# A change to a kernel

A Trainium2 kernel in Tile. Each change is traced through the code before it is run; then its result is given, and at the end why.

## The inputs

From the reference program:

~~~python
D_MODEL = 1024
BATCH = 1
SEQ = 256
DEPTH = 1
CONV_CH = 512
CONV_KERNEL = 31
ATTN_HEADS = 4
ATTN_HEAD_DIM = 64
ATTN_V_DIM = 2 * ATTN_HEAD_DIM
ATTN_WIDTH = ATTN_HEADS * ATTN_V_DIM
MIX_WIDTH = CONV_CH + ATTN_WIDTH
IN_COLS = 2 * CONV_CH + 3 * ATTN_WIDTH
N_EXPERTS = 32
TOP_K = 4
D_FF = D_MODEL
SWIGLU_LIMIT = 7.0
SWIGLU_ALPHA = 1.702
Q_BLOCK = 128
ROW_BLOCK = 256
N_MOD = 6
EPS = 1e-5
kernel_name = "hymba_conformer_diffattn_moe_adaln"
_drawn_inputs = setup_inputs
def setup_inputs(seed: int = 0) -> dict:
    key = jax.random.key(seed)
    ks = jax.random.split(key, 24)
    L, D, E = DEPTH, D_MODEL, N_EXPERTS
    n = lambda k, shape, s: jax.random.normal(k, shape, jnp.float32) * s
    return {
        "x": n(ks[0], (BATCH, SEQ, D), 1.0),
        "c": n(ks[1], (BATCH, D), 1.0),
        "w_ada": n(ks[2], (L, D, N_MOD * D), 0.5 * D ** -0.5),
        "b_ada": n(ks[3], (L, N_MOD * D), 0.02),
        "norm1_g": 1.0 + n(ks[4], (L, D), 0.02),
        "w_in": n(ks[5], (L, D, IN_COLS), D ** -0.5),
        "q_norm_g": 1.0 + n(ks[6], (L, ATTN_HEAD_DIM), 0.02),
        "k_norm_g": 1.0 + n(ks[7], (L, ATTN_HEAD_DIM), 0.02),
        "lambda_q1": n(ks[8], (L, ATTN_HEAD_DIM), 0.1),
        "lambda_k1": n(ks[9], (L, ATTN_HEAD_DIM), 0.1),
        "lambda_q2": n(ks[10], (L, ATTN_HEAD_DIM), 0.1),
        "lambda_k2": n(ks[11], (L, ATTN_HEAD_DIM), 0.1),
        "subln_g": 1.0 + n(ks[12], (L, ATTN_V_DIM), 0.02),
        "conv_w": n(ks[13], (L, CONV_KERNEL, CONV_CH), CONV_KERNEL ** -0.5),
        "conv_b": n(ks[14], (L, CONV_CH), 0.02),
        "conv_ln_g": 1.0 + n(ks[15], (L, CONV_CH), 0.02),
        "conv_ln_b": n(ks[16], (L, CONV_CH), 0.02),
        "w_out": n(ks[17], (L, MIX_WIDTH, D), MIX_WIDTH ** -0.5),
        "norm2_g": 1.0 + n(ks[18], (L, D), 0.02),
        "w_router": n(ks[19], (L, D, E), D ** -0.5),
        "b_router": n(ks[20], (L, E), 0.01),
        "w_gate_up": n(ks[21], (L, E, D, 2 * D_FF), D ** -0.5),
        "b_gate_up": n(ks[22], (L, E, 2 * D_FF), 0.02),
        "w_down": n(ks[23], (L, E, D_FF, D), D_FF ** -0.5),
        "b_down": n(jax.random.fold_in(key, 99), (L, E, D), 0.02),
    }
def setup_inputs(seed=0):
    import zlib
    import numpy as np
    out = dict(_drawn_inputs(seed))
    spreads = {}
    factors = {'norm1_g': 6.111,
     'q_norm_g': 8.0,
     'k_norm_g': 8.0,
     'lambda_q1': 3.524,
     'lambda_k1': 8.0,
     'lambda_q2': 8.0,
     'subln_g': 7.83,
     'conv_b': 8.0,
     'conv_ln_g': 8.0,
     'conv_ln_b': 8.0,
     'norm2_g': 3.878,
     'b_router': 4.593,
     'b_gate_up': 8.0,
     'b_down': 8.0}
    for name, (base, spread) in spreads.items():
        noise = np.random.default_rng([zlib.crc32(name.encode()), seed]).standard_normal(out[name].shape)
        drawn = base * np.exp(spread * noise) if base else spread * noise
        out[name] = __import__('jax').numpy.asarray(drawn.astype(out[name].dtype))
    for name, factor in factors.items():
        out[name] = (out[name] * factor).astype(out[name].dtype)
    return out
~~~

## The kernel

This version passes the check below.

~~~python
import concourse.bass as bass
import concourse.tile as tile
from concourse import mybir
F32 = mybir.dt.float32
BF = mybir.dt.bfloat16
I32 = mybir.dt.int32
AF = mybir.ActivationFunctionType
OP = mybir.AluOpType
AX = mybir.AxisListType
ET = mybir.EngineType
PSUM = bass.MemoryType.PSUM
T = 256
NT = 2
KD = 8
NE = 32
EPS = 1e-5
LAM0 = 0.2
SLOPES = [2.0 ** (-2 * (h + 1)) for h in range(4)]
PC = {}
_n = 0
for _name, _w in (("c", 8), ("n1", 8), ("n2", 8), ("bada", 48), ("cw", 124), ("cb", 4), ("lg", 4), ("lb", 4),
                  ("qg", 1), ("kg", 1), ("sg", 1), ("lam", 256), ("br", 32), ("wr", 256)):
    PC[_name] = (_n, _n + _w)
    _n += _w
NPAR = _n
def hybrid_layer(tc, xT_d, par_d, ada_d, win_d, wout_d, bgu_d, bdn_d, wgu_d, wdn_d, out_d):
    nc = tc.nc
    V, A, G, TE = nc.vector, nc.scalar, nc.gpsimd, nc.tensor
    opened = []
    def pool(**kw):
        p = tc.tile_pool(reuse_waits="tile", **kw)
        r = p.__enter__()
        opened.append((r, p))
        return r
    def close(r):
        i = [j for j, (a, _) in enumerate(opened) if a is r][0]
        opened.pop(i)[1].__exit__(None, None, None)
    cp = pool(name="keep", bufs=1, side="left")
    ringA = pool(name="ringA", bufs=12, side="left")
    mid = pool(name="mid", bufs=1, side="left")
    early = pool(name="early", bufs=1, side="right")
    xT = cp.tile([128, KD, T], F32, name="xT")
    nc.sync.dma_start(xT, xT_d)
    par = mid.tile([128, NPAR], F32, name="par")
    nc.sync.dma_start(par, par_d)
    def pc(name, i=None, j=None):
        a, b = PC[name]
        if i is None:
            return par[:, a:b]
        return par[:, a + i:a + (i + 1 if j is None else j)]
    def chunk(src, pl=None):
        t = (pl or ringA).tile([128, 2048], F32, name="w")
        nc.sync.dma_start(t, src)
        return t
    ADA, WI, WO = {}, {}, {}
    def load_ada(s, q):
        ADA[s, q] = chunk(ada_d[4 * s + q])
    for q in range(4):
        load_ada(1, q)
        load_ada(0, q)
        WI[0, q] = chunk(win_d[q])
    for w in range(3):
        for c in range(2):
            WI[1 + w, c] = chunk(win_d[4 + 2 * w + c])
    bgu = early.tile([NE, 2048], F32, name="s8")
    nc.sync.dma_start(bgu, bgu_d)
    MODS = [(s, q) for s in (4, 3, 2, 5) for q in range(4)]
    for s, q in MODS:
        load_ada(s, q)
    for i in range(2):
        WO[i] = [chunk(wout_d[i, c]) for c in range(2)]
    dgrid = mid.tile([128, 128], I32, name="dgrid")
    G.iota(dgrid, pattern=[[1, 128]], base=0, channel_multiplier=-1)
    iota = cp.tile([128, 64], F32, name="iota")
    G.iota(iota, pattern=[[1, 64]], base=1, channel_multiplier=0, allow_small_or_imprecise_dtypes=True)
    dist = early.tile([128, NT, T], F32, name="dist")
    G.iota(dist, pattern=[[-128, NT], [1, T]], base=0, channel_multiplier=-1,
           allow_small_or_imprecise_dtypes=True)
    identf = cp.tile([128, 128], F32, name="identf")
    V.tensor_scalar(identf, dgrid, 0.0, None, op0=OP.is_equal)
    onesf = mid.tile([128, 2], F32, name="onesf")
    V.memset(onesf, 1.0)
    def rms_scale(ss, n, width, tag, E=V):
        m = mid.tile([128, width], F32, name="rm" + tag)
        E.tensor_scalar(m, ss, 1.0 / n, EPS, op0=OP.mult, op1=OP.add)
        r = (cp if tag == "2" else mid).tile([128, width], F32, name="rr" + tag)
        t = mid.tile([128, width], I32, name="rsi" + tag)
        u = mid.tile([128, width], F32, name="rsu" + tag)
        E.tensor_scalar(t, m.bitcast(I32), -0.5, 1597463007.0, op0=OP.mult, op1=OP.add)
        y = t.bitcast(F32)
        if E is G:
            E.tensor_scalar(m, m, -0.5, None, op0=OP.mult)
        for i in range(3):
            E.tensor_tensor(u, y, y, OP.mult)
            o = r if i == 2 else y
            if E is G:
                E.tensor_tensor(u, u, m, OP.mult)
                E.tensor_scalar(u, u, 1.5, None, op0=OP.add)
                E.tensor_tensor(o, u, y, OP.mult)
            else:
                E.scalar_tensor_tensor(u, u, -0.5, m, op0=OP.mult, op1=OP.mult)
                E.scalar_tensor_tensor(o, u, 1.5, y, op0=OP.add, op1=OP.mult)
        return r
    ps_a = pool(name="ps_a", bufs=1, space=PSUM, side="left")
    cs = mid.tile([128, KD], F32, name="cs")
    A.activation(cs, pc("c"), AF.Sigmoid)
    V.tensor_mul(cs, cs, pc("c"))
    cst = mid.tile([128, KD, 32], F32, name="cst")
    V.memset(cst, 0.0)
    V.tensor_copy(cst[:, :, 0], cs)
    modT = cp.tile([128, 6, KD], F32, name="modT")
    PART = {}
    def mod_a(s, q):
        ga = ps_a.tile([128, 256], F32, name="ga")
        for i in range(2):
            for j in range(4):
                k = 4 * i + j
                TE.matmul(ga[32 * j:32 * j + 32], cst[:, k, :], ADA[s, q][:, k * 256:k * 256 + 256],
                          start=i == 0, stop=i == 1)
        PART[s, q] = part = early.tile([128, 256], F32, name="part", bufs=2)
        A.activation(part, ga, AF.Copy)
    def mod_b(s, q):
        pm = ps_a.tile([128, 2], F32, name="sm")
        part = PART.pop((s, q))
        for k in range(2):
            TE.matmul(pm[:, k:k + 1], part[:, k * 128:k * 128 + 128], onesf[:, 0:1], start=True, stop=True)
        V.tensor_add(modT[:, s, 2 * q:2 * q + 2], pm, pc("bada", 8 * s + 2 * q, 8 * s + 2 * q + 2))
    def spread(ps, r):
        for t in range(NT):
            TE.transpose(ps[:, t * 128:t * 128 + 128], r[:, t:t + 1].to_broadcast([128, 128]), identf)
    order = tc.manual_schedule(engines={ET.PE})
    order.__enter__()
    hT = early.tile([128, KD, T], F32, name="hT")
    sq1 = early.tile([128, KD, T], F32, name="qz")
    for q in range(4):
        A.activation(sq1[:, 2 * q:2 * q + 2], xT[:, 2 * q:2 * q + 2], AF.Square)
    sqs = early.tile([128, T], F32, name="sqs")
    V.tensor_reduce(sqs, sq1.rearrange("p k t -> p t k"), axis=AX.X, op=OP.add)
    ss1 = ps_a.tile([128, 2], F32, name="sm")
    for t in range(NT):
        TE.matmul(ss1[:, t:t + 1], sqs[:, t * 128:t * 128 + 128], onesf[:, 0:1], start=True, stop=True)
    r1 = rms_scale(ss1, 1024, NT, "1")
    ps_c = pool(name="ps_c", bufs=1, space=PSUM, side="right")
    pcv = [ps_c.tile([128, 2, T], F32, name=f"cv{j}") for j in range(4)]
    mod_a(1, 0)
    mod_b(1, 0)
    rb1 = ps_c.tile([128, T], F32, name="rb")
    spread(rb1, r1)
    a1 = mid.tile([128, KD], F32, name="a1")
    for q in range(4):
        V.tensor_mul(hT[:, 2 * q:2 * q + 2], xT[:, 2 * q:2 * q + 2], rb1[:, None, :].to_broadcast([128, 2, T]))
    def scale1(q):
        ks = slice(2 * q, 2 * q + 2)
        V.scalar_tensor_tensor(a1[:, ks], modT[:, 1, ks], 1.0, pc("n1", 2 * q, 2 * q + 2), op0=OP.add, op1=OP.mult)
    def make_h(q):
        for k in range(2 * q, 2 * q + 2):
            if k % 2:
                A.activation(hT[:, k], hT[:, k], AF.Identity, scale=a1[:, k:k + 1], bias=modT[:, 0, k:k + 1])
            else:
                V.tensor_scalar(hT[:, k], hT[:, k], a1[:, k:k + 1], modT[:, 0, k:k + 1],
                                op0=OP.mult, op1=OP.add)
    scale1(0)
    mod_a(0, 0)
    mod_b(0, 0)
    make_h(0)
    def conv_in(q, j, g):
        for kk in range(2):
            k = 2 * q + kk
            o = kk * 1024 + g * 512 + j * 128
            TE.matmul(pcv[j][:, g], WI[0, q][:, o:o + 128], hT[:, k], start=k == 0 and g == 0,
                      stop=k == KD - 1, skip_group_check=True)
    pad = early.tile([128, 4, T + 30], F32, name="pad")
    V.memset(pad[:, :, 0:15], 0.0)
    V.memset(pad[:, :, 15 + T:], 0.0)
    for q in range(4):
        for j in range(4):
            for g in range(2):
                conv_in(q, j, g)
                if q < 3:
                    if (j, g) == (1, 0):
                        mod_a(1, q + 1)
                    elif (j, g) == (2, 0):
                        mod_b(1, q + 1)
                        scale1(q + 1)
                        mod_a(0, q + 1)
                    elif (j, g) == (3, 0):
                        mod_b(0, q + 1)
                        make_h(q + 1)
            if q == 3:
                sg = early.tile([128, T], F32, name="sg", bufs=2)
                A.activation(sg, pcv[j][:, 1], AF.Sigmoid)
                V.tensor_mul(pad[:, j, 15:15 + T], pcv[j][:, 0], sg)
    identb = mid.tile([128, 128], BF, name="identb")
    V.tensor_scalar(identb, dgrid, 0.0, None, op0=OP.is_equal)
    before = mid.tile([128, 128], BF, name="before")
    V.tensor_scalar(before, dgrid, 0.0, None, op0=OP.is_gt)
    onesb = mid.tile([128, 128], BF, name="onesb")
    V.memset(onesb, 1.0)
    mean512 = early.tile([128, 128], F32, name="mean512")
    V.memset(mean512, 1.0 / 512)
    ehot = cp.tile([96, NE], BF, name="ehot")
    eh = early.tile([96, 3, NE], F32, name="eh")
    for i in range(3):
        V.tensor_scalar(eh[:, i], dgrid[:96, :NE], -32.0 * i, None, op0=OP.is_equal)
    V.tensor_add(eh[:, 0], eh[:, 0], eh[:, 1])
    V.tensor_add(ehot, eh[:, 0], eh[:, 2])
    A.activation(dist, dist, AF.Abs)
    alibi = early.tile([128, 4, NT, T], BF, name="alibi")
    for h in range(4):
        A.activation(alibi[:, h], dist, AF.Copy, scale=-SLOPES[h])
    lam = mid.tile([128, 2], F32, name="lam")
    lp = early.tile([128, 2, 64], F32, name="lp")
    for i in range(2):
        V.tensor_mul(lp[:, i], pc("lam", 128 * i, 128 * i + 64), pc("lam", 128 * i + 64, 128 * i + 128))
    V.tensor_reduce(lam, lp, axis=AX.X, op=OP.add)
    gq8 = mid.tile([128, 1], F32, name="gq8")
    V.tensor_scalar(gq8, pc("qg"), 0.125, None, op0=OP.mult)
    sg8 = mid.tile([128, 1], F32, name="sg8")
    V.tensor_scalar(sg8, pc("sg"), 1.0 - LAM0, None, op0=OP.mult)
    qz = early.tile([128, 2, 4, T], F32, name="qz")
    V.memset(qz, 0.0)
    acc = early.tile([128, 4, T], F32, name="acc")
    close(ps_c)
    A.activation(lam, lam, AF.Exp)
    nlam = mid.tile([128, 1], F32, name="nlam")
    V.tensor_sub(nlam, lam[:, 1:2], lam[:, 0:1])
    V.tensor_scalar(nlam, nlam, -LAM0, None, op0=OP.add)
    b3 = cp.tile([96, 2048], BF, name="b3")
    G.tensor_copy(b3[0:32], bgu)
    G.tensor_tensor(bgu, bgu, b3[0:32], OP.subtract)
    b3m = early.tile([NE, 2048], BF, name="osb")
    G.tensor_copy(b3m, bgu)
    G.tensor_copy(b3[32:64], b3m)
    G.tensor_tensor(bgu, bgu, b3m, OP.subtract)
    G.tensor_copy(b3[64:96], bgu)
    ps_s = pool(name="ps_s", bufs=1, space=PSUM, side="right")
    kT = early.tile([128, 4, T], F32, name="kT")
    vt = early.tile([128, NT, 512], F32, name="vt")
    mixT = mid.tile([128, KD, T], F32, name="mixT")
    pall = early.tile([128, 8, T], F32, name="s8")
    osb = early.tile([128, 8, 128], F32, name="osb")
    sso = mid.tile([128, 8], F32, name="sso")
    PQ, SQ = {}, {}
    def proj(w, t, ks=range(KD)):
        if ks[0] == 0:
            PQ[w, t] = ps_s.tile([128, 512], F32, name="pq", bufs=4)
        for k in ks:
            TE.matmul(PQ[w, t], hT[:, k, t * 128:t * 128 + 128],
                      WI[1 + w, k // 4][:, (k % 4) * 512:(k % 4) * 512 + 512], start=k == 0, stop=k == KD - 1)
    def head_squares(w, t):
        if t == 0:
            SQ[w] = mid.tile([128, NT, 8], F32, name=f"sq{w}")
        sq = early.tile([128, 512], F32, name="sqq", bufs=2)
        A.activation(sq, PQ[w, t], AF.Square)
        V.tensor_reduce(SQ[w][:, t], sq.rearrange("p (g i) -> p g i", i=64), axis=AX.X, op=OP.add)
    def head_norm(w):
        r = rms_scale(SQ[w].rearrange("p a b -> p (a b)"), 64, 16, f"q{w}", G)
        for t in range(NT):
            qn = early.tile([128, 8, 64], F32, name="qn", bufs=2)
            V.tensor_mul(qn, PQ[w, t].rearrange("p (g i) -> p g i", i=64),
                         r[:, 8 * t:8 * t + 8, None].to_broadcast([128, 8, 64]))
            PQ[w, t] = qn
    def head_turn(w, t):
        qn = PQ[w, t]
        tp = ps_s.tile([128, 4, 128], F32, name="pt", bufs=2)
        for h in range(4):
            TE.transpose(tp[:, h], qn[:, 2 * h:2 * h + 2].rearrange("p a b -> p (a b)"), identf)
        ts = slice(t * 128, t * 128 + 128)
        if w == 0:
            A.activation(qz[0:64, 0, :, ts], tp[0:64], AF.Copy, scale=gq8[0:64])
            A.activation(qz[64:128, 1, :, ts], tp[64:128], AF.Copy, scale=gq8[64:128])
        else:
            A.activation(kT[:, :, ts], tp, AF.Copy, scale=pc("kg"))
    def scores(u):
        h, t = divmod(u, 2)
        sp = ps_s.tile([128, 2, T], F32, name="pq", bufs=4)
        for c in range(2):
            TE.matmul(sp[:, c], qz[:, c, h, t * 128:t * 128 + 128], kT[:, h], start=c == 0, stop=False,
                      skip_group_check=True)
        TE.matmul(sp, identb, alibi[:, h, t, None, :].to_broadcast([128, 2, T]), start=False, stop=True,
                  skip_group_check=True)
        nm = early.tile([128, 2], F32, name="nm", bufs=2)
        V.tensor_reduce(nm, sp, axis=AX.X, op=OP.max, negate=True)
        p1 = early.tile([128, T], F32, name="p1", bufs=2)
        sm = early.tile([128, 2], F32, name="smx", bufs=2)
        for c in range(2):
            A.activation(pall[:, u] if c == 0 else p1, sp[:, c], AF.Exp, bias=nm[:, c:c + 1],
                         accum_out=sm[:, c:c + 1])
        V.reciprocal(sm, sm)
        V.tensor_mul(sm[:, 1:2], sm[:, 1:2], nlam)
        V.tensor_scalar(pall[:, u], pall[:, u], sm[:, 0:1], None, op0=OP.mult)
        V.scalar_tensor_tensor(pall[:, u], p1, sm[:, 1:2], pall[:, u], op0=OP.mult, op1=OP.add)
    PT = {}
    def turn_p(u):
        pt = ps_s.tile([128, NT, 128], F32, name="pt", bufs=2)
        for kt in range(NT):
            TE.transpose(pt[:, kt], pall[:, u, kt * 128:kt * 128 + 128], identf)
        PT[u] = early.tile([128, NT, 128], F32, name="pT", bufs=2)
        A.activation(PT[u], pt, AF.Copy)
    def attend(u):
        h = u // 2
        po = ps_s.tile([128, 512], F32, name="pq", bufs=4)[:, 0:128]
        for kt in range(NT):
            TE.matmul(po, PT[u][:, kt], vt[:, kt, h * 128:h * 128 + 128], start=kt == 0, stop=kt == NT - 1)
        V.tensor_copy(osb[:, u], po)
        ot = early.tile([128, 128], F32, name="ot", bufs=2)
        A.activation(ot, po, AF.Square, accum_out=sso[:, u:u + 1])
    todo = list(MODS)
    half_done = []
    def mods(n=1):
        for _ in range(n):
            if half_done:
                mod_b(*half_done.pop())
            elif todo:
                half_done.append(todo.pop(0))
                mod_a(*half_done[0])
    lo, hi = range(4), range(4, 8)
    for t in range(NT):
        proj(0, t)
        head_squares(0, t)
    head_norm(0)
    mods()
    proj(1, 0, lo)
    mods(2)
    proj(1, 0, hi)
    head_squares(1, 0)
    mods(2)
    head_turn(0, 0)
    head_turn(0, 1)
    proj(1, 1, lo)
    mods(2)
    proj(1, 1, hi)
    head_squares(1, 1)
    head_norm(1)
    mods(2)
    proj(2, 0, lo)
    mods(2)
    proj(2, 0, hi)
    A.activation(vt[:, 0], PQ[2, 0], AF.Copy)
    mods(2)
    head_turn(1, 0)
    head_turn(1, 1)
    for u in range(8):
        scores(u)
        if u < 4:
            proj(2, 1, range(2 * u, 2 * u + 2))
            if u == 3:
                A.activation(vt[:, 1], PQ[2, 1], AF.Copy)
        mods(2)
    turn_p(0)
    for u in range(8):
        if u < 7:
            turn_p(u + 1)
        attend(u)
    for j in range(4):
        V.tensor_scalar(acc[:, j], pad[:, j, 0:T], pc("cw", 31 * j), pc("cb", j), op0=OP.mult, op1=OP.add)
        for i in range(1, 31):
            V.scalar_tensor_tensor(acc[:, j], pad[:, j, i:i + T], pc("cw", 31 * j + i), acc[:, j],
                                   op0=OP.mult, op1=OP.add)
    mods()
    mu = ps_s.tile([128, T], F32, name="pq", bufs=4)
    for j in range(4):
        TE.matmul(mu, mean512, acc[:, j], start=j == 0, stop=j == 3)
    V.tensor_sub(acc, acc, mu[:, None, :].to_broadcast([128, 4, T]))
    sqc = early.tile([128, 4, T + 30], F32, name="pad")
    A.activation(sqc[:, :, :T], acc, AF.Square)
    ro = rms_scale(sso, 128, 8, "o")
    for u in range(8):
        V.tensor_scalar(osb[:, u], osb[:, u], ro[:, u:u + 1], None, op0=OP.mult)
    mods()
    vs = ps_s.tile([128, 2], F32, name="pq", bufs=4)
    for t in range(NT):
        for j in range(4):
            TE.matmul(vs[:, t:t + 1], sqc[:, j, t * 128:t * 128 + 128], onesf[:, 0:1], start=j == 0, stop=j == 3)
    rv = rms_scale(vs, 512, NT, "c")
    for h in range(4):
        pt = ps_s.tile([128, NT, 128], F32, name="pt", bufs=2)
        for t in range(NT):
            TE.transpose(pt[:, t], osb[:, 2 * h + t], identf)
        A.activation(mixT[:, 4 + h], pt.rearrange("p a b -> p (a b)"), AF.Copy, scale=sg8)
    mods()
    rbc = ps_s.tile([128, T], F32, name="pq", bufs=4)
    spread(rbc, rv)
    V.tensor_mul(acc, acc, rbc[:, None, :].to_broadcast([128, 4, T]))
    for j in range(4):
        A.activation(sqc[:, j, :T], acc[:, j], AF.Sigmoid, scale=pc("lg", j), bias=pc("lb", j))
        V.tensor_scalar(acc[:, j], acc[:, j], pc("lg", j), pc("lb", j), op0=OP.mult, op1=OP.add)
        V.tensor_mul(mixT[:, j], acc[:, j], sqc[:, j, :T])
    mods(16)
    close(ps_s)
    close(early)
    close(ps_a)
    ringB = pool(name="ringB", bufs=7, side="right")
    late = pool(name="late", bufs=1, side="right")
    pattern = [ringA] * 8 + [ringB] * 7 + [ringA] * 4
    counter = [0]
    def wchunk(src):
        pl = pattern[counter[0] % len(pattern)]
        counter[0] += 1
        return chunk(src, pl)
    ps_n = pool(name="ps_n", bufs=1, space=PSUM, side="left")
    ps_o = pool(name="ps_o", bufs=1, space=PSUM, side="right")
    a2 = cp.tile([128, KD], F32, name="a2")
    V.scalar_tensor_tensor(a2, modT[:, 4], 1.0, pc("n2"), op0=OP.add, op1=OP.mult)
    sh2 = modT[:, 3]
    wr = mid.tile([128, KD, NE], F32, name="wr")
    V.tensor_mul(wr, pc("wr").rearrange("p (k e) -> p k e", e=NE), a2[:, :, None].to_broadcast([128, KD, NE]))
    po4 = [ps_o.tile([128, 2, T], F32, name=f"po{i}") for i in range(4)]
    x2 = xT
    xtok = cp.tile([128, NT, 1024], F32, name="xtok")
    ss2 = ps_n.tile([128, 2], F32, name="sm")
    pl = ps_n.tile([128, NT, NE], F32, name="pl")
    S2 = {}
    def out_proj(d, i, first):
        for k in range(4):
            o = (k % 2) * 1024 + d * 128
            TE.matmul(po4[d // 2][:, d % 2], WO[i][k // 2][:, o:o + 128], mixT[:, 4 * i + k],
                      start=first and k == 0 and d % 2 == 0, stop=not first and k == 3, skip_group_check=True)
    def residual(d):
        V.scalar_tensor_tensor(x2[:, d], po4[d // 2][:, d % 2], modT[:, 2, d:d + 1], xT[:, d],
                               op0=OP.mult, op1=OP.add)
        S2[d] = late.tile([128, T], F32, name="s2", bufs=3)
        A.activation(S2[d], x2[:, d], AF.Square)
    def route(d):
        for t in range(NT):
            ts = slice(t * 128, t * 128 + 128)
            TE.matmul(pl[:, t], x2[:, d, ts], wr[:, d], start=d == 0 and t == 0, stop=d == KD - 1,
                      skip_group_check=True)
            TE.matmul(ss2[:, t:t + 1], S2[d][:, ts], onesf[:, 0:1], start=d == 0 and t == 0, stop=d == KD - 1,
                      skip_group_check=True)
    def turn_x(t, q):
        px = ps_n.tile([128, 4, 128], F32, name="px", bufs=2)
        for i in range(4):
            TE.transpose(px[:, i], x2[:, 4 * q + i, t * 128:t * 128 + 128], identf)
        A.activation(xtok[:, t, q * 512:q * 512 + 512], px.rearrange("p a b -> p (a b)"), AF.Copy)
    for d in range(KD):
        out_proj(d, 1, True)
    sb = ps_n.tile([128, NE], F32, name="px", bufs=2)
    for k in range(KD):
        TE.matmul(sb, sh2[:, k:k + 1].to_broadcast([128, 128]), pc("wr", 32 * k, 32 * k + 32),
                  start=k == 0, stop=k == KD - 1)
    rbias = mid.tile([128, NE], F32, name="rbias")
    V.tensor_add(rbias, sb, pc("br"))
    for d in range(KD):
        out_proj(d, 0, False)
        residual(d)
        if d > 0:
            route(d - 1)
        if d in (5, 7):
            turn_x((d - 5) // 2, 0)
    route(KD - 1)
    for t in range(NT):
        turn_x(t, 1)
    close(ps_o)
    r2 = rms_scale(ss2, 1024, NT, "2")
    L = mid.tile([128, NT, NE], F32, name="L")
    m8 = mid.tile([128, NT, 8], F32, name="m8")
    mk = mid.tile([128, NT, NE], F32, name="mk")
    eq = mid.tile([128, NT, NE], F32, name="eq")
    need = mid.tile([128, NT], F32, name="need")
    cum = mid.tile([128, NT, NE], F32, name="cum")
    ge = cp.tile([128, NT, NE], F32, name="ge")
    nmx = mid.tile([128, NT], F32, name="nmx")
    gs = mid.tile([128, NT], F32, name="gs")
    mkb = mid.tile([128, NT, NE], BF, name="mkb")
    for t in range(NT):
        V.scalar_tensor_tensor(L[:, t], pl[:, t], r2[:, t:t + 1], rbias, op0=OP.mult, op1=OP.add)
    for t in range(NT):
        V.max(m8[:, t], L[:, t])
    fourth = m8[:, :, 3:4].to_broadcast([128, NT, NE])
    V.tensor_tensor(eq, L, fourth, OP.is_equal)
    V.tensor_tensor(mk, L, fourth, OP.is_gt)
    V.tensor_reduce(need, mk, axis=AX.X, op=OP.add, negate=True)
    for t in range(NT):
        V.tensor_tensor_scan(cum[:, t], eq[:, t], eq[:, t], 0.0, op0=OP.add, op1=OP.max)
    V.tensor_scalar(need, need, 4.0, None, op0=OP.add)
    for t in range(NT):
        V.scalar_tensor_tensor(eq[:, t], cum[:, t], need[:, t:t + 1], eq[:, t], op0=OP.is_le, op1=OP.mult)
    V.tensor_add(mkb, mk, eq)
    pp = ps_n.tile([128, 3, NE], F32, name="px", bufs=2)
    TE.matmul(pp[:, 0], before, mkb[:, 0], start=True, stop=True)
    TE.matmul(pp[:, 1], onesb, mkb[:, 0], start=True, stop=False)
    TE.matmul(pp[:, 1], before, mkb[:, 1], start=False, stop=True)
    TE.matmul(pp[:, 2], onesb, mkb[:, 0], start=True, stop=False)
    TE.matmul(pp[:, 2], onesb, mkb[:, 1], start=False, stop=True)
    V.tensor_add(mk, mk, eq)
    pos = cp.tile([128, NT, NE], F32, name="pos")
    V.scalar_tensor_tensor(pos, pp[:, 0:2], 1.0, mk, op0=OP.add, op1=OP.mult)
    cnt = cp.tile([1, NE + 2], I32, name="cnt")
    XG, S, O, PP = {}, {}, {}, {}
    def affine(dst, src, k):
        if k % 2:
            A.activation(dst, src, AF.Identity, scale=a2[:, k:k + 1], bias=sh2[:, k:k + 1])
        else:
            V.tensor_scalar(dst, src, a2[:, k:k + 1], sh2[:, k:k + 1], op0=OP.mult, op1=OP.add)
    def hots(p, name, weight):
        hot = wk.tile([128, NT, 2, 64], F32, name=name)
        for t in range(NT):
            for i in range(2):
                e = 2 * p + i
                V.tensor_scalar(hot[:, t, i], iota, pos[:, t, e:e + 1], weight(t, e), op0=OP.is_equal, op1=OP.mult)
        return hot.rearrange("p a b c -> p a (b c)")
    def prep_hot(p):
        PP[p] = hots(p, "hot", lambda t, e: r2[:, t:t + 1])
        XG[p] = wk.tile([128, KD, 128], F32, name="xg", bufs=2)
    def prep_gather(p, q, tag="misc"):
        px = ps_e.tile([128, 4, 128], F32, name=tag)
        for i in range(4):
            k = 4 * q + i
            for t in range(NT):
                TE.matmul(px[:, i], xtok[:, t, k * 128:k * 128 + 128], PP[p][:, t], start=t == 0, stop=t == NT - 1)
        for i in range(4):
            affine(XG[p][:, 4 * q + i], px[:, i], 4 * q + i)
    def prep_s(p):
        hot = hots(p, "hotg", lambda t, e: ge[:, t, e:e + 1])
        px = ps_e.tile([128, NT, 128], F32, name="misc")
        for t in range(NT):
            TE.transpose(px[:, t], hot[:, t], identf)
        S[p] = wk.tile([128, NT, 128], F32, name="s", bufs=2)
        A.activation(S[p], px, AF.Copy)
    def scatter(p):
        for d in range(KD):
            TE.matmul(Y[d // 2][:, d % 2], O[p][:, d * 128:d * 128 + 128], S[p].rearrange("p a b -> p (a b)"),
                      start=False, stop=False, skip_group_check=True)
    def gate_up(e, xg, W, g):
        P = ps_e.tile([128, 512], F32, name=("pg", "pu")[g])
        for k in range(KD):
            for n in range(2):
                o = (k % 2) * 1024 + n * 512
                TE.matmul(P[64 * n:64 * n + 64], xg[:, k], W[k // 2][:, o:o + 512], start=k == 0, stop=False)
        for n in range(2):
            o = g * 1024 + n * 512
            TE.matmul(P[64 * n:64 * n + 64], ehot[:, e:e + 1].to_broadcast([96, 64]), b3[:, o:o + 512],
                      start=False, stop=True)
        return P
    def act_g(P, sg=None):
        gp = wk.tile([128, 512], F32, name="gp")
        V.tensor_scalar(gp, P, 7.0, None, op0=OP.min)
        if sg is None:
            sg = wk.tile([128, 512], F32, name="sg")
        A.activation(sg, gp, AF.Sigmoid, scale=1.702)
        V.tensor_mul(sg, gp, sg)
        return sg
    def act_u(P, sg):
        y = wk.tile([128, 512], F32, name="gp")
        V.tensor_scalar(y, P, -7.0, 7.0, op0=OP.max, op1=OP.min)
        V.scalar_tensor_tensor(y, y, 1.0, sg, op0=OP.add, op1=OP.mult)
        return y
    def turn(y, yT=None):
        px = ps_e.tile([128, 4, 128], F32, name="misc")
        for j in range(4):
            TE.transpose(px[:, j], y[:, j * 128:j * 128 + 128], identf)
        if yT is None:
            yT = wk.tile([128, 4, 128], F32, name="yT")
        A.activation(yT, px, AF.Copy)
        return yT
    def down(yT, W):
        P = ps_e.tile([128, 512], F32, name="pd")
        for f in range(8):
            for n in range(2):
                o = (f % 2) * 1024 + n * 512
                half, j = divmod(f, 4)
                TE.matmul(P[64 * n:64 * n + 64], yT[:, j, half * 64:half * 64 + 64], W[f // 2][:, o:o + 512],
                          start=f == 0, stop=f == 7)
        return P
    def extra_gate(e, b, W):
        hot = more1.rearrange("p (a b c) -> p a b c", a=2, b=NT)
        for t in range(NT):
            V.tensor_scalar(hot[:, 0, t], iota, 64.0 * b, pos[:, t, e:e + 1], op0=OP.add, op1=OP.is_equal)
        for t in range(NT):
            V.tensor_scalar(hot[:, 1, t], hot[:, 0, t], r2[:, t:t + 1], None, op0=OP.mult)
        px = ps_e.tile([128, KD, 64], F32, name="misc")
        for k in range(KD):
            for t in range(NT):
                TE.matmul(px[:, k], xtok[:, t, k * 128:k * 128 + 128], hot[:, 1, t], start=t == 0,
                          stop=t == NT - 1)
        xg = more2.rearrange("p (k s) -> p k s", k=KD)
        for k in range(KD):
            affine(xg[:, k], px[:, k], k)
        for t in range(NT):
            V.tensor_scalar(hot[:, 0, t], hot[:, 0, t], ge[:, t, e:e + 1], None, op0=OP.mult)
        act_g(gate_up(e, xg, W, 0), more3)
    def extra_up(e, W):
        hot = more1.rearrange("p (a b c) -> p a b c", a=2, b=NT)
        y = act_u(gate_up(e, more2.rearrange("p (k s) -> p k s", k=KD), W, 1), more3)
        px = ps_e.tile([128, NT, 128], F32, name="misc")
        for t in range(NT):
            TE.transpose(px[0:64, t], hot[:, 0, t], identf)
        A.activation(more1[0:64].rearrange("p (a b) -> p a b", a=NT), px[0:64], AF.Copy)
        turn(y, more2.rearrange("p (a b) -> p a b", a=4))
    def extra_down(W):
        P = down(more2.rearrange("p (a b) -> p a b", a=4), W)
        for h in range(2):
            V.tensor_copy(more2[0:64], P[64 * h:64 * h + 64])
            for d in range(4 * h, 4 * h + 4):
                TE.matmul(Y[d // 2][:, d % 2], more2[0:64, (d % 4) * 128:(d % 4) * 128 + 128], more1[0:64],
                          start=False, stop=False, skip_group_check=True)
    def extra(e, b, W):
        extra_gate(e, b, W[0:4])
        extra_up(e, W[4:8])
        extra_down(W[8:12])
    def count(i, engines=(ET.PE, ET.Activation, ET.DVE)):
        return nc.values_load(cnt[0:1, i:i + 1], engines=engines, min_val=0, max_val=T,
                              skip_runtime_bounds_check_because="a count of tokens")
    def expert_weights(e):
        return ([wchunk(wgu_d[e, c // 4, c % 4]) for c in range(8)]
                + [wchunk(wdn_d[e, c]) for c in range(4)])
    V.tensor_copy(cnt[:, :NE], pp[0:1, 2])
    most = mid.tile([1, 1], F32, name="most")
    V.tensor_reduce(most, pp[0:1, 2], axis=AX.X, op=OP.max)
    V.tensor_copy(cnt[:, NE:NE + 1], most)
    V.tensor_scalar(nmx, m8[:, :, 0], -1.0, None, op0=OP.mult)
    for t in range(NT):
        A.activation(ge[:, t], L[:, t], AF.Exp, bias=nmx[:, t:t + 1])
    V.tensor_mul(ge, ge, mk)
    V.tensor_reduce(gs, ge, axis=AX.X, op=OP.add)
    V.reciprocal(gs, gs)
    V.tensor_mul(ge, ge, gs[:, :, None].to_broadcast([128, NT, NE]))
    close(late)
    close(ps_n)
    close(mid)
    wk = pool(name="work", bufs=1, side="left")
    ps_y = pool(name="ps_y", bufs=1, space=PSUM, side="left")
    ps_e = pool(name="ps_e", bufs=1, space=PSUM, side="right")
    more1 = wk.tile([128, 256], F32, name="more1")
    more2 = wk.tile([128, 512], F32, name="more2")
    more3 = wk.tile([128, 512], F32, name="more3")
    Y = [ps_y.tile([128, 2, T], F32, name=f"y{i}") for i in range(4)]
    with tc.high_priority():
        prep_hot(0)
    prep_gather(0, 0)
    prep_gather(0, 1, "pd")
    zero = wk.tile([128, 512], BF, name="zero")
    V.memset(zero, 0.0)
    for e in range(NE):
        p, i = divmod(e, 2)
        W = expert_weights(e)
        xg = XG[p][:, :, 64 * i:64 * i + 64]
        sg = act_g(gate_up(e, xg, W[0:4], 0))
        n = count(e)
        if e == 0:
            for j in range(4):
                TE.matmul(Y[j].rearrange("p a b -> p (a b)"), zero[:, 0:128], zero, start=True, stop=False,
                          skip_group_check=True)
        with tc.If(n > 64):
            extra_gate(e, 1, W[0:4])
        if i == 0 and p + 1 < NE // 2:
            prep_hot(p + 1)
        y = act_u(gate_up(e, xg, W[4:8], 1), sg)
        if p + 1 < NE // 2:
            prep_gather(p + 1, i)
        yT = turn(y)
        with tc.If(n > 64):
            extra_up(e, W[4:8])
        if i == 0 and p:
            scatter(p - 1)
        if i == 1:
            prep_s(p)
        P = down(yT, W[8:12])
        if i == 0:
            O[p] = wk.tile([128, 1024], F32, name="o")
        for h in range(2):
            dst = O[p][64 * i:64 * i + 64, 512 * h:512 * h + 512]
            if h == 0:
                V.tensor_copy(dst, P[0:64])
            else:
                A.activation(dst, P[64:128], AF.Copy)
        with tc.If(n > 64):
            extra_down(W[8:12])
        if e == 4:
            pg = ps_e.tile([128, T], F32, name="misc")
            for t in range(NT):
                TE.transpose(pg[0:32, t * 128:t * 128 + 128], ge[:, t], identf)
            bdn = wk.tile([NE, 1024], F32, name="hotg")
            nc.gpsimd.dma_start(bdn, bdn_d)
            gT = wk.tile([NE, T], F32, name="s", bufs=2)
            V.tensor_copy(gT, pg[0:32])
            for d in range(KD):
                TE.matmul(Y[d // 2][:, d % 2], bdn[:, d * 128:d * 128 + 128], gT, start=False, stop=False,
                          skip_group_check=True)
    scatter(NE // 2 - 1)
    every = (ET.PE, ET.Activation, ET.DVE, ET.SP)
    most_n = count(NE, every)
    with tc.If(most_n > 128):
        for e in range(NE):
            n = count(e, every)
            with tc.If(n > 128):
                W = expert_weights(e)
                extra(e, 2, W)
                with tc.If(n > 192):
                    extra(e, 3, W)
    for d in range(KD):
        V.scalar_tensor_tensor(x2[:, d], Y[d // 2][:, d % 2], modT[:, 5, d:d + 1], x2[:, d],
                               op0=OP.mult, op1=OP.add)
        if d % 4 == 3:
            nc.sync.dma_start(out_d[:, d - 3:d + 1], x2[:, d - 3:d + 1])
    order.__exit__(None, None, None)
    for r, p in reversed(opened):
        p.__exit__(None, None, None)
def kernel(**inputs):
    import numpy as np
    import concourse.bacc as bacc
    from concourse.bass_utils import run_bass_kernel_spmd
    a = {k: np.asarray(v) for k, v in inputs.items()}
    def cols(v):
        return v.reshape(-1, 128).T
    def rows(v):
        return np.broadcast_to(v.reshape(1, -1), (128, v.size))
    par = np.concatenate([
        cols(a["c"][0]), cols(a["norm1_g"][0]), cols(a["norm2_g"][0]), cols(a["b_ada"][0]),
        a["conv_w"][0].reshape(31, 4, 128).transpose(2, 1, 0).reshape(128, 124),
        cols(a["conv_b"][0]), cols(a["conv_ln_g"][0]), cols(a["conv_ln_b"][0]),
        np.concatenate([a["q_norm_g"][0]] * 2)[:, None], np.concatenate([a["k_norm_g"][0]] * 2)[:, None],
        a["subln_g"][0][:, None],
        rows(np.concatenate([a[f"lambda_{n}"][0] for n in ("q1", "k1", "q2", "k2")])),
        rows(a["b_router"][0]),
        a["w_router"][0].reshape(8, 128, 32).transpose(1, 0, 2).reshape(128, 256)], axis=1)
    w_in = a["w_in"][0]
    win = np.empty((10, 128, 2048), np.float32)
    win[:4] = w_in[:, :1024].reshape(4, 2, 128, 1024).transpose(0, 2, 1, 3).reshape(4, 128, 2048)
    win[4:] = w_in[:, 1024:].reshape(2, 4, 128, 3, 512).transpose(3, 0, 2, 1, 4).reshape(6, 128, 2048)
    arrays = {
        "xT": a["x"][0].reshape(256, 8, 128).transpose(2, 1, 0),
        "par": par,
        "ada": a["w_ada"][0].reshape(8, 128, 24, 256).transpose(2, 1, 0, 3).reshape(24, 128, 2048),
        "win": win,
        "wout": a["w_out"][0].reshape(2, 2, 2, 128, 1024).transpose(0, 1, 3, 2, 4).reshape(2, 2, 128, 2048),
        "bgu": a["b_gate_up"][0],
        "bdn": a["b_down"][0],
        "wgu": a["w_gate_up"][0].reshape(32, 4, 2, 128, 2, 1024).transpose(0, 4, 1, 3, 2, 5)
                                .reshape(32, 2, 4, 128, 2048),
        "wdn": a["w_down"][0].reshape(32, 4, 2, 128, 1024).transpose(0, 1, 3, 2, 4).reshape(32, 4, 128, 2048),
    }
    arrays = {f"in_{k}_dram": np.ascontiguousarray(v) for k, v in arrays.items()}
    nc = bacc.Bacc("TRN2", target_bir_lowering=False, num_devices=1)
    args = [nc.dram_tensor(k, v.shape, mybir.dt.from_np(v.dtype), kind="ExternalInput").ap()
            for k, v in arrays.items()]
    args.append(nc.dram_tensor("out_0_dram", (128, 8, 256), F32, kind="ExternalOutput").ap())
    with tile.TileContext(nc) as tc:
        hybrid_layer(tc, *args)
    r = run_bass_kernel_spmd(nc, [arrays], core_ids=[0])
    got = np.asarray(r.results[0]["out_0_dram"])
    return np.ascontiguousarray(got.transpose(2, 1, 0)).reshape(1, 256, 1024)
~~~

## The check

Each version is built for the chip and then run in the instruction-level simulator with its race detector on. The run must end, and the outputs must be finite and agree with the reference within bounds. A version can fail by a data race, a semaphore race, a deadlock, NaN or inf, wrong values, a read of memory that it has not written, or a refusal by the build. The simulator fills memory that was never written with NaN and refuses most reads of bytes that still belong to an earlier tile. Tile gives a tile its slot at its first write; tiles of one tag take their slots in the order in which the code first writes them, while other ready work may be reordered; a deadlock over slots is found when the kernel is built.

## Change 1, to the kernel above

~~~diff
--- before.py
+++ after.py
@@ -23,7 +23,7 @@
     PC[_name] = (_n, _n + _w)
     _n += _w
 NPAR = _n
-def hybrid_layer(tc, xT_d, par_d, ada_d, win_d, wout_d, bgu_d, bdn_d, wgu_d, wdn_d, out_d):
+def hybrid_layer(tc, xT_d, par_d, ada_d, gat_d, win_d, wout_d, bgu_d, bdn_d, wgu_d, wdn_d, out_d):
     nc = tc.nc
     V, A, G, TE = nc.vector, nc.scalar, nc.gpsimd, nc.tensor
     opened = []
@@ -39,10 +39,10 @@
     ringA = pool(name="ringA", bufs=12, side="left")
     mid = pool(name="mid", bufs=1, side="left")
     early = pool(name="early", bufs=1, side="right")
+    par = mid.tile([128, NPAR], F32, name="par")
+    nc.sync.dma_start(par, par_d)
     xT = cp.tile([128, KD, T], F32, name="xT")
     nc.sync.dma_start(xT, xT_d)
-    par = mid.tile([128, NPAR], F32, name="par")
-    nc.sync.dma_start(par, par_d)
     def pc(name, i=None, j=None):
         a, b = PC[name]
         if i is None:
@@ -54,32 +54,37 @@
         return t
     ADA, WI, WO = {}, {}, {}
     def load_ada(s, q):
-        ADA[s, q] = chunk(ada_d[4 * s + q])
+        ADA[s, q] = chunk(gat_d[q] if s == 2 else ada_d[4 * (s - (s > 2)) + q])
+    bgu = early.tile([NE, 2048], F32, name="s8")
     for q in range(4):
         load_ada(1, q)
         load_ada(0, q)
         WI[0, q] = chunk(win_d[q])
+        if q == 0:
+            nc.sync.dma_start(bgu, bgu_d)
     for w in range(3):
         for c in range(2):
             WI[1 + w, c] = chunk(win_d[4 + 2 * w + c])
-    bgu = early.tile([NE, 2048], F32, name="s8")
-    nc.sync.dma_start(bgu, bgu_d)
-    MODS = [(s, q) for s in (4, 3, 2, 5) for q in range(4)]
+    MODS = [(s, q) for s in (4, 3) for q in range(4)]
     for s, q in MODS:
         load_ada(s, q)
-    for i in range(2):
+    for q in range(4):
+        load_ada(2, q)
+    for i in (1, 0):
         WO[i] = [chunk(wout_d[i, c]) for c in range(2)]
     dgrid = mid.tile([128, 128], I32, name="dgrid")
     G.iota(dgrid, pattern=[[1, 128]], base=0, channel_multiplier=-1)
     iota = cp.tile([128, 64], F32, name="iota")
     G.iota(iota, pattern=[[1, 64]], base=1, channel_multiplier=0, allow_small_or_imprecise_dtypes=True)
-    dist = early.tile([128, NT, T], F32, name="dist")
+    dist = early.tile([128, NT, T], F32, name="sqq", bufs=2)
     G.iota(dist, pattern=[[-128, NT], [1, T]], base=0, channel_multiplier=-1,
            allow_small_or_imprecise_dtypes=True)
     identf = cp.tile([128, 128], F32, name="identf")
     V.tensor_scalar(identf, dgrid, 0.0, None, op0=OP.is_equal)
     onesf = mid.tile([128, 2], F32, name="onesf")
     V.memset(onesf, 1.0)
+    zero = mid.tile([128, 512], BF, name="zero")
+    V.memset(zero, 0.0)
     def rms_scale(ss, n, width, tag, E=V):
         m = mid.tile([128, width], F32, name="rm" + tag)
         E.tensor_scalar(m, ss, 1.0 / n, EPS, op0=OP.mult, op1=OP.add)
@@ -125,30 +130,40 @@
         for k in range(2):
             TE.matmul(pm[:, k:k + 1], part[:, k * 128:k * 128 + 128], onesf[:, 0:1], start=True, stop=True)
         V.tensor_add(modT[:, s, 2 * q:2 * q + 2], pm, pc("bada", 8 * s + 2 * q, 8 * s + 2 * q + 2))
+    def gate_section(s):
+        for q in range(4):
+            for i in range(2):
+                w = ADA[s, q][:, i * 1024:i * 1024 + 1024]
+                V.scalar_tensor_tensor(w, w, 1.0, crow, op0=OP.mult, op1=OP.mult,
+                                       accum_out=modT[:, s, 2 * q + i:2 * q + i + 1])
+        V.tensor_add(modT[:, s], modT[:, s], pc("bada", 8 * s, 8 * s + 8))
     def spread(ps, r):
         for t in range(NT):
             TE.transpose(ps[:, t * 128:t * 128 + 128], r[:, t:t + 1].to_broadcast([128, 128]), identf)
     order = tc.manual_schedule(engines={ET.PE})
     order.__enter__()
+    warm = ps_a.tile([128, 512], F32, name="ga")
+    for i in range(16):
+        TE.matmul(warm, zero[:, 0:128], zero, start=True, stop=True)
     hT = early.tile([128, KD, T], F32, name="hT")
     sq1 = early.tile([128, KD, T], F32, name="qz")
     for q in range(4):
         A.activation(sq1[:, 2 * q:2 * q + 2], xT[:, 2 * q:2 * q + 2], AF.Square)
-    sqs = early.tile([128, T], F32, name="sqs")
-    V.tensor_reduce(sqs, sq1.rearrange("p k t -> p t k"), axis=AX.X, op=OP.add)
     ss1 = ps_a.tile([128, 2], F32, name="sm")
-    for t in range(NT):
-        TE.matmul(ss1[:, t:t + 1], sqs[:, t * 128:t * 128 + 128], onesf[:, 0:1], start=True, stop=True)
+    for k in range(KD):
+        for t in range(NT):
+            TE.matmul(ss1[:, t:t + 1], sq1[:, k, t * 128:t * 128 + 128], onesf[:, 0:1],
+                      start=k == 0 and t == 0, stop=k == KD - 1, skip_group_check=True)
     r1 = rms_scale(ss1, 1024, NT, "1")
     ps_c = pool(name="ps_c", bufs=1, space=PSUM, side="right")
     pcv = [ps_c.tile([128, 2, T], F32, name=f"cv{j}") for j in range(4)]
     mod_a(1, 0)
     mod_b(1, 0)
+    mod_a(0, 0)
     rb1 = ps_c.tile([128, T], F32, name="rb")
     spread(rb1, r1)
+    mod_b(0, 0)
     a1 = mid.tile([128, KD], F32, name="a1")
-    for q in range(4):
-        V.tensor_mul(hT[:, 2 * q:2 * q + 2], xT[:, 2 * q:2 * q + 2], rb1[:, None, :].to_broadcast([128, 2, T]))
     def scale1(q):
         ks = slice(2 * q, 2 * q + 2)
         V.scalar_tensor_tensor(a1[:, ks], modT[:, 1, ks], 1.0, pc("n1", 2 * q, 2 * q + 2), op0=OP.add, op1=OP.mult)
@@ -160,9 +175,10 @@
                 V.tensor_scalar(hT[:, k], hT[:, k], a1[:, k:k + 1], modT[:, 0, k:k + 1],
                                 op0=OP.mult, op1=OP.add)
     scale1(0)
-    mod_a(0, 0)
-    mod_b(0, 0)
-    make_h(0)
+    for q in range(4):
+        V.tensor_mul(hT[:, 2 * q:2 * q + 2], xT[:, 2 * q:2 * q + 2], rb1[:, None, :].to_broadcast([128, 2, T]))
+        if q == 0:
+            make_h(0)
     def conv_in(q, j, g):
         for kk in range(2):
             k = 2 * q + kk
@@ -190,6 +206,20 @@
                 sg = early.tile([128, T], F32, name="sg", bufs=2)
                 A.activation(sg, pcv[j][:, 1], AF.Sigmoid)
                 V.tensor_mul(pad[:, j, 15:15 + T], pcv[j][:, 0], sg)
+    b3 = cp.tile([96, 2048], BF, name="b3")
+    G.tensor_copy(b3[0:32], bgu)
+    G.tensor_tensor(bgu, bgu, b3[0:32], OP.subtract)
+    b3m = early.tile([NE, 2048], BF, name="osb")
+    G.tensor_copy(b3m, bgu)
+    G.tensor_copy(b3[32:64], b3m)
+    G.tensor_tensor(bgu, bgu, b3m, OP.subtract)
+    G.tensor_copy(b3[64:96], bgu)
+    crow = cp.tile([128, 1024], F32, name="crow")
+    pcr = ps_c.tile([128, 512], F32, name="cr")
+    for k in range(KD):
+        TE.transpose(pcr[:, (k % 4) * 128:(k % 4) * 128 + 128], cs[:, k:k + 1].to_broadcast([128, 128]), identf)
+        if k % 4 == 3:
+            A.activation(crow[:, (k - 3) * 128:(k + 1) * 128], pcr, AF.Copy)
     identb = mid.tile([128, 128], BF, name="identb")
     V.tensor_scalar(identb, dgrid, 0.0, None, op0=OP.is_equal)
     before = mid.tile([128, 128], BF, name="before")
@@ -218,21 +248,13 @@
     sg8 = mid.tile([128, 1], F32, name="sg8")
     V.tensor_scalar(sg8, pc("sg"), 1.0 - LAM0, None, op0=OP.mult)
     qz = early.tile([128, 2, 4, T], F32, name="qz")
-    V.memset(qz, 0.0)
+    G.memset(qz, 0.0)
     acc = early.tile([128, 4, T], F32, name="acc")
     close(ps_c)
     A.activation(lam, lam, AF.Exp)
     nlam = mid.tile([128, 1], F32, name="nlam")
     V.tensor_sub(nlam, lam[:, 1:2], lam[:, 0:1])
     V.tensor_scalar(nlam, nlam, -LAM0, None, op0=OP.add)
-    b3 = cp.tile([96, 2048], BF, name="b3")
-    G.tensor_copy(b3[0:32], bgu)
-    G.tensor_tensor(bgu, bgu, b3[0:32], OP.subtract)
-    b3m = early.tile([NE, 2048], BF, name="osb")
-    G.tensor_copy(b3m, bgu)
-    G.tensor_copy(b3[32:64], b3m)
-    G.tensor_tensor(bgu, bgu, b3m, OP.subtract)
-    G.tensor_copy(b3[64:96], bgu)
     ps_s = pool(name="ps_s", bufs=1, space=PSUM, side="right")
     kT = early.tile([128, 4, T], F32, name="kT")
     vt = early.tile([128, NT, 512], F32, name="vt")
@@ -254,7 +276,7 @@
         A.activation(sq, PQ[w, t], AF.Square)
         V.tensor_reduce(SQ[w][:, t], sq.rearrange("p (g i) -> p g i", i=64), axis=AX.X, op=OP.add)
     def head_norm(w):
-        r = rms_scale(SQ[w].rearrange("p a b -> p (a b)"), 64, 16, f"q{w}", G)
+        r = rms_scale(SQ[w].rearrange("p a b -> p (a b)"), 64, 16, f"q{w}")
         for t in range(NT):
             qn = early.tile([128, 8, 64], F32, name="qn", bufs=2)
             V.tensor_mul(qn, PQ[w, t].rearrange("p (g i) -> p g i", i=64),
@@ -281,7 +303,7 @@
                   skip_group_check=True)
         nm = early.tile([128, 2], F32, name="nm", bufs=2)
         V.tensor_reduce(nm, sp, axis=AX.X, op=OP.max, negate=True)
-        p1 = early.tile([128, T], F32, name="p1", bufs=2)
+        p1 = early.tile([128, T], F32, name="sg", bufs=2)
         sm = early.tile([128, 2], F32, name="smx", bufs=2)
         for c in range(2):
             A.activation(pall[:, u] if c == 0 else p1, sp[:, c], AF.Exp, bias=nm[:, c:c + 1],
@@ -314,6 +336,24 @@
             elif todo:
                 half_done.append(todo.pop(0))
                 mod_a(*half_done[0])
+    def tap(j, i):
+        return pad[:, j, i:i + T], pc("cw", 31 * j + i)
+    for i in range(31):
+        x, w = tap(3, i)
+        if i == 0:
+            G.tensor_scalar(acc[:, 3], x, w, pc("cb", 3), op0=OP.mult, op1=OP.add)
+        else:
+            prod = early.tile([128, T], F32, name="prod", bufs=2)
+            G.tensor_scalar(prod, x, w, None, op0=OP.mult)
+            G.tensor_tensor(acc[:, 3], acc[:, 3], prod, OP.add)
+    def conv_taps():
+        for j in range(3):
+            for i in range(31):
+                x, w = tap(j, i)
+                if i == 0:
+                    V.tensor_scalar(acc[:, j], x, w, pc("cb", j), op0=OP.mult, op1=OP.add)
+                else:
+                    V.scalar_tensor_tensor(acc[:, j], x, w, acc[:, j], op0=OP.mult, op1=OP.add)
     lo, hi = range(4), range(4, 8)
     for t in range(NT):
         proj(0, t)
@@ -352,11 +392,7 @@
         if u < 7:
             turn_p(u + 1)
         attend(u)
-    for j in range(4):
-        V.tensor_scalar(acc[:, j], pad[:, j, 0:T], pc("cw", 31 * j), pc("cb", j), op0=OP.mult, op1=OP.add)
-        for i in range(1, 31):
-            V.scalar_tensor_tensor(acc[:, j], pad[:, j, i:i + T], pc("cw", 31 * j + i), acc[:, j],
-                                   op0=OP.mult, op1=OP.add)
+    conv_taps()
     mods()
     mu = ps_s.tile([128, T], F32, name="pq", bufs=4)
     for j in range(4):
@@ -386,7 +422,7 @@
         A.activation(sqc[:, j, :T], acc[:, j], AF.Sigmoid, scale=pc("lg", j), bias=pc("lb", j))
         V.tensor_scalar(acc[:, j], acc[:, j], pc("lg", j), pc("lb", j), op0=OP.mult, op1=OP.add)
         V.tensor_mul(mixT[:, j], acc[:, j], sqc[:, j, :T])
-    mods(16)
+    gate_section(2)
     close(ps_s)
     close(early)
     close(ps_a)
@@ -635,6 +671,9 @@
     for e in range(NE):
         p, i = divmod(e, 2)
         W = expert_weights(e)
+        if e == 0:
+            for q in range(4):
+                ADA[5, q] = wchunk(gat_d[4 + q])
         xg = XG[p][:, :, 64 * i:64 * i + 64]
         sg = act_g(gate_up(e, xg, W[0:4], 0))
         n = count(e)
@@ -667,16 +706,19 @@
                 A.activation(dst, P[64:128], AF.Copy)
         with tc.If(n > 64):
             extra_down(W[8:12])
+        if e == 0:
+            gate_section(5)
         if e == 4:
             pg = ps_e.tile([128, T], F32, name="misc")
             for t in range(NT):
                 TE.transpose(pg[0:32, t * 128:t * 128 + 128], ge[:, t], identf)
-            bdn = wk.tile([NE, 1024], F32, name="hotg")
-            nc.gpsimd.dma_start(bdn, bdn_d)
+            bdn = [wk.tile([NE, 512], F32, name=nm) for nm in ("sg", "gp")]
+            for h in range(2):
+                nc.gpsimd.dma_start(bdn[h], bdn_d[:, 512 * h:512 * h + 512])
             gT = wk.tile([NE, T], F32, name="s", bufs=2)
             V.tensor_copy(gT, pg[0:32])
             for d in range(KD):
-                TE.matmul(Y[d // 2][:, d % 2], bdn[:, d * 128:d * 128 + 128], gT, start=False, stop=False,
+                TE.matmul(Y[d // 2][:, d % 2], bdn[d // 4][:, (d % 4) * 128:(d % 4) * 128 + 128], gT, start=False, stop=False,
                           skip_group_check=True)
     scatter(NE // 2 - 1)
     every = (ET.PE, ET.Activation, ET.DVE, ET.SP)
@@ -722,7 +764,12 @@
     arrays = {
         "xT": a["x"][0].reshape(256, 8, 128).transpose(2, 1, 0),
         "par": par,
-        "ada": a["w_ada"][0].reshape(8, 128, 24, 256).transpose(2, 1, 0, 3).reshape(24, 128, 2048),
+        "ada": np.concatenate([
+            a["w_ada"][0][:, s * 1024:(s + 1) * 1024].reshape(8, 128, 4, 256).transpose(2, 1, 0, 3)
+            .reshape(4, 128, 2048) for s in (0, 1, 3, 4)]),
+        "gat": np.concatenate([
+            a["w_ada"][0][:, s * 1024:(s + 1) * 1024].T.reshape(4, 2, 128, 1024).transpose(0, 2, 1, 3)
+            .reshape(4, 128, 2048) for s in (2, 5)]),
         "win": win,
         "wout": a["w_out"][0].reshape(2, 2, 2, 128, 1024).transpose(0, 1, 3, 2, 4).reshape(2, 2, 128, 2048),
         "bgu": a["b_gate_up"][0],
~~~

### Trace

**Step 1. The diff, hunk by hunk.**
- Signature and host: `gat_d` is added. `ada` keeps sections 0, 1, 3, 4; `gat` holds 2 and 5 transposed.
- `par` (mid) is loaded before `xT` (cp). `load_ada` is reindexed, and `bgu` is loaded after the first triple.
- `MODS` shrinks to sections 4 and 3. Four section 2 chunks follow, then `WO[1]` and `WO[0]`.
- `dist` moves to tag `sqq`, and `p1` to tag `sg`. A `zero` tile appears in mid.
- `gate_section(s)` reads `ADA`, `crow` and `par`, and writes `modT`.
- Sixteen warm matmuls go into `ga`. `ss1` accumulates over k, and `sqs` is removed.
- `mod_a(0, 0)`, `mod_b(0, 0)` and `make_h(0)` are reordered.
- The b3 split moves earlier. `crow` (cp) and `pcr` (ps_c, tag `cr`) are new.
- `qz` is zeroed on G, and `head_norm` runs on V.
- Taps of j=3 go to G with tag `prod`; the others stay on V.
- `mods(16)` becomes `gate_section(2)`.
- At e == 0 there are four more ring chunks and `gate_section(5)`. `bdn` is split over tags `sg` and `gp`.

**Step 2. Host layout and indices.** For s=3, `4 * (s - (s > 2)) + q` gives 8+q, and s=4 gives 12+q. The concatenation (0, 1, 3, 4) puts section 3 at 8..11 and section 4 at 12..15, so these match. For `gat`, the output column is q*256 + i*128 + p, stored at `[q][p, i*1024 + in]`. `gate_section` reads `i * 1024` and writes column `2 * q + i` of partition p, which is the layout `mod_b` uses. `gat_d[q]` is section 2 and `gat_d[4 + q]` is section 5. The argument order of `arrays` (xT, par, ada, gat, win...) follows the signature.

**Step 3. crow.** Does the transpose give c in every partition? The input is `cs[j, k]` broadcast along the free axis, so the output at [i, j] is `cs[j, k]`, the element k*128+j, in every row. At k=3 columns 0..511 are copied, and at k=7 columns 512..1023. The second round of writes to `pcr` is ordered behind the first copy, being the same tile. `crow` is in cp and stays open to the end.

**Step 4. PSUM.** ps_a has `ga` and `sm`, 2 banks; `warm` at 512 fp32 is exactly one bank. ps_c has cv0..cv3, `rb` and `cr`, 6 banks. The total is 8 of 8. In `ss1`, k=0 t=0 carries start and clears the bank's bits. Then t=1 finds its bit clear and overwrites, and k=1..7 add to both columns. That is the legal idiom in the Trainium skill's PSUM page: `first_mm` only on the first matmul, with disjoint columns. The warm tile is never read, and the next `ga` matmul starts its own group, i == 0 with start.

**Step 5. PE order around the reordered front.** PE runs warm, ss1, mod_a(1,0), mod_b(1,0), mod_a(0,0), spread, mod_b(0,0). The second `ga` needs ACT's copy of the first, which needs only earlier PE work. `pm` reuses `sm` after V has read `ss1` in `rms_scale` and the earlier `pm`. `make_h(0)` touches hT chunks 0 and 1 after the q=0 multiply and after modT sections 1 and 0 for q=0. No cycle appears.

**Step 6. SBUF in the early phase.** The sum is near the limit, so it is formed in bytes per partition, small tiles rounded to 32.
- cp: 8192+256+512+192+4096+64+32+8192+256+256+32+160 = 22240, plus `crow` 4096 = 26336.
- ringA: 12*8192 = 98304.
- mid: 3040 for `par`, 8192 for `mixT`, 1024 each for `cst`, `wr` and `zero`, and the rest about 4128, giving about 18432.
- early: s8 8192, sqq 4096, part 2048, hT 8192, qz 8192, pad 4576, sg 2048, mean512 512, eh 384, alibi 4096, lp 512, acc 4096, osb 4096, kT 4096, vt 4096, qn 4096, nm and smx 128, pT 2048, ot 1024, prod 2048 = 68576.

The total is 211648 against 224 KiB − 16 KiB = 212992, so it fits with 1344 to spare.

**Step 7. SBUF in the expert phase.** cp 26336 + ringA 98304 + ringB 57344 = 181984, leaving 31008. Work is 5120 (more1..3) + hot 1024 + xg 8192 + hotg 1024 + s 2048 + gp 2048 + sg 2048 + yT 2048 + o 4096 + zero 1024 = 28672. It fits.

**Step 8. Shared tags.** `dist` is the first `sqq` tile, and its last reader is the alibi activation, which waits on no later `sqq` tile. The four `sg` tiles come before the `p1` tiles and are read by the pad multiply. The `qz` memset on G waits for `sq1`, whose last readers are the ss1 matmuls. `bgu` leaves `s8` before `pall` is written. At e == 4, `bdn[0]` takes tag `sg` after `act_u` has read the former `sg`, and `bdn[1]` takes `gp` after the turn of y. e=5 waits for the matmuls that read them.

**Step 9. Convolution on G.** i=0 writes `acc[:, 3]` with cb, and i=1..30 multiply into `prod` and add. All operands are SBUF, which Pool may read. V does j=0..2. Tap indices `31 * j + i` reach 123 of 124. The final `acc` readers wait on both.

**Step 10. Rings.** Early chunks number 12+6+8+4+4 = 34. The last 8 (section 2 and WO) stay held in 12 slots while everything before is consumed, so there is no blockage. At e=0, counters 0..7 are ringA and 8..11 ringB. The `ADA[5]` chunks take 12..14 in ringB (7 of 7) and 15 in ringA. e=1 takes 16..18 and 0..7 of ringA, then one ringB. The tail starts at 388 mod 19 = 8. A run of 12 never needs more than 12 ringA or 7 ringB slots.

**Step 11. Are all mods done without `mods(16)`?** Eight sections' quarters need 16 calls. The calls before the scores number 13, and 16 more follow in the score loop. They are all done.

**Step 12. gate_section(5): who holds each operand at e == 0?** `ADA[5, q]` is in the rings, while `crow` and `modT` are in cp. The last line is `V.tensor_add(modT[:, s], modT[:, s], pc("bada", 8 * s, 8 * s + 8))`. `pc` returns `par[:, a + 40:a + 48]`, and `par = mid.tile(...)`. Before the loop stands `close(mid)`, followed at once by `wk = pool(name="work", bufs=1, side="left")`. Since mid was the top of the left stack, work starts where mid began. `par` is mid's first tile, at its offset 0 under a bump layout. bada starts at PC offset 24, so section 5 is columns 64..71, bytes 256..287 of that region. In declared order that lies in `more1` (1024 bytes), a tile written only in the If bodies; whichever work tile covers it, the bytes are no longer `par`'s. In the passing code section 5 was finished by the `mods` calls, before that close, and the values needed later (`a2`, `ge`, `pos`, `rr2`, `modT` among them) are in cp. Nothing in the diff moves `par` or copies bada to cp. The read is therefore of a released tile.

**Step 13. Accumulating operand.** `scalar_tensor_tensor` with `accum_out` is taken as a free-axis sum. The Trainium skill does not say which reduction it gives, so this stays a lesser doubt.

**Step 14. Weighing.** Layout, banks, rings and space all close. The use of `par` after `close(mid)` is on the unconditional path at e == 0 and happens on every schedule. It should be met as a read of bytes that are not the tile's any more. An outright builder refusal, or a wait cycle from the late access, is the less likely form. The forecast is a stale-tile read.

Verdict before the run: it reads memory that it has not written, or goes out of bounds (chance of passing: 5 in 100).

### Result

The version passed the check.

## Why change 1 passed

A near version was refused by the build:

~~~text
ValueError: Not enough space for pool "work" with 31 kb per partition, max_allocated=0 in MemoryType.SB. There was 30.125 kb per partition left
  Pool allocated at kernel.py:32
  line 786, in kernel: hybrid_layer(tc, *args)
  line 740, in hybrid_layer: p.__exit__(None, None, None)
~~~

From that version to this one:

~~~diff
--- before.py
+++ after.py
@@ -713,10 +713,11 @@
             for t in range(NT):
                 TE.transpose(pg[0:32, t * 128:t * 128 + 128], ge[:, t], identf)
-            bdn = wk.tile([NE, 1024], F32, name="hotg")
-            nc.gpsimd.dma_start(bdn, bdn_d)
+            bdn = [wk.tile([NE, 512], F32, name=nm) for nm in ("sg", "gp")]
+            for h in range(2):
+                nc.gpsimd.dma_start(bdn[h], bdn_d[:, 512 * h:512 * h + 512])
             gT = wk.tile([NE, T], F32, name="s", bufs=2)
             V.tensor_copy(gT, pg[0:32])
             for d in range(KD):
-                TE.matmul(Y[d // 2][:, d % 2], bdn[:, d * 128:d * 128 + 128], gT, start=False, stop=False,
+                TE.matmul(Y[d // 2][:, d % 2], bdn[d // 4][:, (d % 4) * 128:(d % 4) * 128 + 128], gT, start=False, stop=False,
                           skip_group_check=True)
     scatter(NE // 2 - 1)
~~~

The place where the near version failed is the "work" pool. The new `crow = cp.tile([128, 1024], F32, name="crow")` keeps 4096 bytes in cp to the end. In the near version, `bdn = wk.tile([NE, 1024], F32, name="hotg")` made tag `hotg` 4096 bytes wide where its hot tiles need 1024. Work then needed 31744 bytes, the 31 kb of the message, against 30.125 kb (30848 bytes) left.

This version loads two [NE, 512] halves into `sg` and `gp`, already 2048 bytes each. `hotg` falls to 1024 and work to 28672 bytes, 28 KiB. `bdn[d // 4][:, (d % 4) * 128:(d % 4) * 128 + 128]` picks the same columns. The deciding rules are that a tag is sized to its largest tile (Tile's stated behaviour) and that the pool must fit (the message).

The late read of `par` after `close(mid)` also ran clean. Tile makes a tile's release depend on all its accessors, and the pools use `reuse_waits="tile"`, so a work tile over `par` likely waits for `gate_section(5)`. That section uses no PE instruction and no work tile, so it can likely be scheduled ahead of the first If that writes `more1`. The actual placement and order are not printed.

On a chip. No chip run of this version is shown, and a pass in the simulator leaves that open.

The trace in hindsight. Step 12 went wrong. It took `close(mid)` followed by `wk = pool(name="work", bufs=1, side="left")` to end `par` at once, and concluded "The read is therefore of a released tile." It never asked when a release takes effect. The helper `pool` passes `reuse_waits="tile"`, and a release depends on every accessor, including the later `pc("bada", 8 * s, 8 * s + 8)`. The question to follow was whether the first `more1` write could wait on that add without a cycle; step 14 mentioned a cycle without tracing it.

Step 7 reached the right 28672 bytes, but its 31008 left is 160 bytes above the message's 30848. If the same limit holds in the early phase, step 6's spare of 1344 becomes 1184. Step 7 did not name the `bdn` split as what keeps `hotg` at 1024. In step 11 the 16 calls serve eight quarters of two sections. The second fault feared in step 13 did not show: the passing version has that operand and its values were accepted.

To carry over. When a change adds a long-lived tile, recompute each later pool with every tag at its widest tile, including a one-off tile that borrows the tag. When a tile is read after its pool's close, trace whether the tile reusing its bytes can wait for that read without a cycle, rather than treating the close as the release.
